# A change to a kernel

A Trainium2 kernel in raw Bass. Each change is traced through the code before it is run; then its result is given, and at the end why.

## The inputs

From the reference program:

~~~python
D_MODEL = 1024
BATCH = 1
SEQ = 256
DEPTH = 2
PLE_DIM = 256
FOX_HEADS = 8
FOX_HEAD_DIM = 64
FOX_WIDTH = FOX_HEADS * FOX_HEAD_DIM
Q_BLOCK = 128
POOL_WINDOWS = (2, 4, 8, 16)
POOL_GROUPS = 4
POOL_GROUP_DIM = 128
POOL_WIDTH = POOL_GROUPS * POOL_GROUP_DIM
GDN_HEADS = 4
GDN_HEAD_DIM = 128
GDN_WIDTH = GDN_HEADS * GDN_HEAD_DIM
GDN_CONV = 4
GDN_CHUNK = 64
N_BRANCHES = 3
IN_SPLITS = (3 * FOX_WIDTH, FOX_HEADS, POOL_WIDTH, 3 * GDN_WIDTH, GDN_HEADS, GDN_HEADS, GDN_WIDTH, N_BRANCHES * D_MODEL)
IN_WIDTH = sum(IN_SPLITS)
PEER_HEADS = 8
PEER_KEYS = 128
PEER_N_EXPERTS = PEER_KEYS * PEER_KEYS
PEER_QUERY_DIM = 256
PEER_HALF = PEER_QUERY_DIM // 2
PEER_TOPK = 16
PEER_TOKEN_BLOCK = 128
DEEPNORM_ALPHA = (2 * DEPTH) ** 0.25
DEEPNORM_BETA = (8 * DEPTH) ** -0.25
LN_EPS = 1e-5
RMS_EPS = 1e-6
L2_EPS = 1e-6
kernel_name = "hybrid_fox_pool_gdn_peer_deepnorm"
_drawn_inputs = setup_inputs
def setup_inputs(seed: int = 0) -> dict:
    key = jax.random.key(seed)
    ks = jax.random.split(key, 26)
    f32 = jnp.float32
    nrm = lambda k, shape, s: jax.random.normal(k, shape, f32) * s
    dt = jnp.exp(jax.random.uniform(ks[9], (DEPTH, GDN_HEADS), f32, math.log(1e-3), math.log(1e-1)))
    return {
        "x": nrm(ks[0], (BATCH, SEQ, D_MODEL), 1.0),
        "p": nrm(ks[1], (DEPTH, BATCH, SEQ, PLE_DIM), 1.0),
        "w_in": nrm(ks[2], (DEPTH, D_MODEL, IN_WIDTH), D_MODEL ** -0.5),
        "fox_fb": 3.0 + nrm(ks[3], (DEPTH, FOX_HEADS), 0.5),
        "pool_w": nrm(ks[4], (DEPTH, POOL_GROUPS, POOL_GROUP_DIM, POOL_GROUP_DIM), POOL_GROUP_DIM ** -0.5),
        "pool_scale": 1.0 + nrm(ks[5], (DEPTH, POOL_WIDTH), 0.1),
        "gdn_conv": nrm(ks[6], (DEPTH, GDN_CONV, 1, 3 * GDN_WIDTH), GDN_CONV ** -0.5),
        "gdn_a_log": jnp.log(jax.random.uniform(ks[7], (DEPTH, GDN_HEADS), f32, 1.0, 16.0)),
        "gdn_dt_bias": dt + jnp.log(-jnp.expm1(-dt)),
        "gdn_norm": 1.0 + nrm(ks[8], (DEPTH, GDN_HEAD_DIM), 0.05),
        "w_branch": nrm(ks[10], (DEPTH, N_BRANCHES, FOX_WIDTH, D_MODEL), FOX_WIDTH ** -0.5),
        "w_out": nrm(ks[11], (DEPTH, D_MODEL, D_MODEL), D_MODEL ** -0.5 * DEEPNORM_BETA),
        "ln1_g": 1.0 + nrm(ks[12], (DEPTH, D_MODEL), 0.05),
        "ln1_b": nrm(ks[13], (DEPTH, D_MODEL), 0.02),
        "peer_wq": nrm(ks[14], (DEPTH, D_MODEL, PEER_HEADS * PEER_QUERY_DIM), D_MODEL ** -0.5),
        "peer_k1": nrm(ks[15], (DEPTH, PEER_HEADS, PEER_KEYS, PEER_HALF), PEER_HALF ** -0.5),
        "peer_k2": nrm(ks[16], (DEPTH, PEER_HEADS, PEER_KEYS, PEER_HALF), PEER_HALF ** -0.5),
        "peer_u": nrm(ks[17], (DEPTH, PEER_N_EXPERTS, D_MODEL), D_MODEL ** -0.5),
        "peer_v": nrm(ks[18], (DEPTH, PEER_N_EXPERTS, D_MODEL), DEEPNORM_BETA),
        "ple_gate": nrm(ks[19], (DEPTH, D_MODEL, D_MODEL), D_MODEL ** -0.5),
        "ple_proj": nrm(ks[20], (DEPTH, PLE_DIM, D_MODEL), PLE_DIM ** -0.5 * DEEPNORM_BETA),
        "ln2_g": 1.0 + nrm(ks[21], (DEPTH, D_MODEL), 0.05),
        "ln2_b": nrm(ks[22], (DEPTH, D_MODEL), 0.02),
    }
def setup_inputs(seed=0):
    import zlib
    import numpy as np
    out = dict(_drawn_inputs(seed))
    spreads = {}
    factors = {}
    for name, (base, spread) in spreads.items():
        noise = np.random.default_rng([zlib.crc32(name.encode()), seed]).standard_normal(out[name].shape)
        drawn = base * np.exp(spread * noise) if base else spread * noise
        out[name] = __import__('jax').numpy.asarray(drawn.astype(out[name].dtype))
    for name, factor in factors.items():
        out[name] = (out[name] * factor).astype(out[name].dtype)
    return out
~~~

## The kernel

This version passes the check below. Parts that the changes do not touch are left out, as marked.

~~~python
import itertools
from contextlib import ExitStack
import numpy as np
import concourse.bass as bass
from concourse import mybir
F32 = mybir.dt.float32
F32R = mybir.dt.float32r
U32 = mybir.dt.uint32
ALU = mybir.AluOpType
ACT = mybir.ActivationFunctionType
AX_X = mybir.AxisListType.X
P = 128
D = 1024
KT = D // P
T = 256
NB = T // P
DEPTH = 2
PLE = 256
FH, FD = 8, 64
GH, GD = 4, 128
CHUNK = 64
WINDOWS = (2, 4, 8, 16)
CONV = 4
BW = 512
EH, KEYS, TOPK = 8, 128, 16
NE = KEYS * KEYS
ALPHA = (2 * DEPTH) ** 0.25
LN_EPS, RMS_EPS, L2_EPS = 1e-5, 1e-6, 1e-6
MASKED = -1e30
LEVELS = 6
LEAD_RUNS = ((0, 2, 0, 8), (2, 6, 0, 2))
REST_RUNS = ((0, 1, 8, 8), (2, 2, 2, 3), (4, 1, 2, 1), (8, 8, 0, 1))
NLEAD = sum(n * w for _, n, _, w in LEAD_RUNS)
NCAND = NLEAD + sum(n * w for _, n, _, w in REST_RUNS)
PIECE = 1024
RAWS, HIS = 7, 6
C_ID, C_TRI, C_ONES, C_BTRI, C_AFTER, C_ZERO, C_CMASK = (i * P for i in range(7))
C_DMASK = 7 * P + 32
C_CID = C_DMASK + CHUNK
C_LEV = C_CID + CHUNK
C_BAND = C_LEV + LEVELS * CHUNK
C_IOTA = C_BAND + 3 * 4 * P
C_SIGN = C_IOTA + 64
NCONST = C_SIGN + 48
Q_CONV, Q_PSC, Q_NORM = 0, 48, 52
Q_BIAS, Q_ALOG = 56, 72
Q_WS = 80
Q_PW = Q_WS + KT * 16
Q_PT = Q_PW + 512
NPARAM = Q_PT + 2 * T
RING = 8
RANKS = EH * TOPK
AHEAD = 2
SELECT_LINKS = 27
HALF = TOPK // 2
ROW_LINKS = TOPK
# ... lines 57 to 67 left out
    def fs(b, hp):
        return [("fs", b, hp, j) for j in range(2)]
    def gate(n):
        return [[("gate", n, c, b) for b in range(2)] for c in range(2)]
    def br(n):
        return [[("br", n, c, b) for b in range(2)] for c in range(2)]
    halves = [("wide", i, j, b) for i in range(3) for j in range(4) for b in range(2)][3:]
    def gated(n):
        out = []
        for step in [halves.pop(0) for _ in range(n)]:
            out += [step] + ([("wide_out", step[1], step[3])] if step[2] == 3 and step[1] < 2 else [])
        return out
    def attend(k):
        out = [("shares", *divmod(k - 1, 4))] if 1 <= k < 9 else []
        out += [("fo", *divmod(k - 3, 4))] if k >= 3 else []
        out += [("pt", *divmod(k - 2, 4))] if 2 <= k < 10 else []
        return out + (fs(*divmod(k, 4)) if k < 8 else [])
    def exponentials(k):
        return [("exps", *divmod(k, 4))] if k < 8 else []
# ... lines 87 to 118 left out
NO_BANK = {"outa", "wide", "wide_out", "late", "o", "shares", "exps", "softplus", "onorm", "stats", "ln1", "ln2", "select", "texp", "wqh", "pgw", "row", "experts"}
STEPS = steps()
def rows_later(kinds, rows):
    out, held = [], []
    first = STEPS.index(("wqh", 1, 0))
# ... lines 124 to 134 left out
def first_products(L):
    turns = [[("hT", b, q) for q in range(2)] for b in range(2)]
    def products(b, js):
        return [("poolw", b, j) for j in js]
    if L:
        first = products(0, (0, 1)) + turns[1] + products(0, (2, 3)) + products(1, (0, 1)) + [("smallT",)] + products(1, (2, 3))
    else:
        first = turns[0] + turns[1]
        for j in range(4):
            first += products(0, (j,)) + products(1, (j,)) + [("smallT",)] * (j == 1)
    return first + STEPS[STEPS.index(("small", 0)):]
PE_STEPS = [first_products(L) for L in range(DEPTH)]
ACT_STEPS = rows_later(("wq", "sc", "pp", "pg"), 1)
DVE_STEPS = rows_later(("pg",), 2)
FILLS = [s for s in STEPS if s[0] not in NO_BANK]
NBANK = 6
# ... lines 151 to 179 left out
GROUPS = group_list()
GROUP_OF = {step: i for i, g in enumerate(GROUPS) for step in g[0]}
PIECES = [(i, j) for i, g in enumerate(GROUPS) for j in range(len(g[2]))]
SPLIT_PIECES = [(i, j) for i, j in PIECES if GROUPS[i][1]]
QUERY_PIECES = [[(GROUP_OF[("wq", hd // 2, hd % 2) if hd else ("wq0", 0)], j) for j in range(2)] for hd in range(EH)]
KEY_PIECES = [(GROUP_OF["sc", 0, 1], j) for j in range(2)]
PROJECTION_PIECES = [(GROUP_OF["pp", 0, 0], j) for j in range(2)]
EXTRAS = QUERY_PIECES[4] + QUERY_PIECES[5] + PROJECTION_PIECES
EXTRAS += QUERY_PIECES[3] + QUERY_PIECES[6] + QUERY_PIECES[7] + QUERY_PIECES[1] + QUERY_PIECES[2] + QUERY_PIECES[0] + KEY_PIECES
RING_PIECES = [piece for piece in PIECES if piece not in EXTRAS]
COUNTED = [(i, j) for i, j in RING_PIECES if GROUPS[i][2][j] is None]
def dense_splits(lo):
    order = [i for i, g in enumerate(GROUPS) if g[1]]
    at = {}
# ... lines 194 to 206 left out
SPLIT_AT = dense_splits(False)
LO_SPLIT_AT = dense_splits(True)
def build(nc, x, weights, params, lnrows, consts, experts, cum_rows, out):
    with ExitStack() as ctx:
        def sb(name, cols, dt=F32):
            return ctx.enter_context(nc.sbuf_tensor(name, [P, cols], dt))
        def sem(name):
            return ctx.enter_context(nc.semaphore(name))
# ... lines 215 to 218 left out
        def two_ways(name, cols):
            with nc.sbuf_tensor(name + "_r", [P, cols], F32R) as rounded:
                pass
            return sb(name, cols), rounded
# ... lines 223 to 232 left out
        def at(off, n):
            return arena[:, off:off + n]
# ... lines 235 to 264 left out
        DT = at(5120, 512).rearrange("p (b n) -> p b n", b=2)
        osq = at(20492, 512)
        rr = at(1024, 2048).rearrange("p (b d) -> p b d", b=2)
        slots = [at(2 * D * i, 2 * D) for i in range(4)] + [at(21516 + 2 * D * i, 2 * D) for i in range(2)]
        slots += [at(15680, 2 * D), cst[:, C_DMASK:C_DMASK + 2 * D]]
        qpT = at(20320, 1024).rearrange("p (k t) -> p k t", k=4)
        base = at(8192, 2048).rearrange("p (b d) -> p b d", b=2)
        scs_flat = at(10240, 4096)
        scs = scs_flat.rearrange("p (b l n) -> p b l n", b=2, l=16)
        sl = at(14336, 256).rearrange("p (s n) -> p s n", s=2)
        tv = at(14592, 32).rearrange("p (s k) -> p s k", s=2)
        tif = at(14624, 32).rearrange("p (s k) -> p s k", s=2)
        cand, candi = at(14656, NCAND), at(14720, NCAND)
        top, posf, idxf, texp = (at(14784 + 16 * i, 16) for i in range(4))
        eq = at(14848, TOPK * NCAND).rearrange("p (k c) -> p k c", k=TOPK)
        diag = at(17760, 512).rearrange("p (i n) -> p i n", i=4)
        emb_gate = at(18272, 2048).rearrange("p (b d) -> p b d", b=2)
        tiu = sb("tiu", 32, U32)[:, :].rearrange("p (s k) -> p s k", s=2)
        posu = sb("posu", TOPK, U32)
        idxu = sb("idxu", NB * RANKS, U32)
        stage = sb("stage", 16, U32)
        wts = sb("wts", NB * RANKS)
        wst, dots, gel, gw = sb("wst", 16), sb("dots", 16), sb("gel", 16), sb("gw", 16)
        tsum, trec = sb("tsum", 1), sb("trec", 1)
        smallT = at(6656, T)
        cumT = at(6656, T)
        sm = sb("sm", 32)[:, :].rearrange("p (b n) -> p b n", b=2)
        spy, spe, spu, spl, spz, spd = (sb(f"sp{i}", 24)[:, :].rearrange("p (b n) -> p b n", b=2) for i in range(6))
        logs = sb("logs", 24)[:, :].rearrange("p (b n) -> p b n", b=2)
        spb, beta = sb("spb", 8)[:, :].rearrange("p (b n) -> p b n", b=2), sb("beta", 8)[:, :].rearrange("p (b n) -> p b n", b=2)
        aexp = sb("aexp", 4)
        cneg = sb("cneg", 24)[:, :].rearrange("p (b n) -> p b n", b=2)
        cpos, ecum = (sb(n, 16)[:, :].rearrange("p (b n) -> p b n", b=2) for n in ("cpos", "ecum"))
        glast, egl = (sb(n, 16)[:, :].rearrange("p (b n) -> p b n", b=2) for n in ("glast", "egl"))
        ssq, rsq = (sb(n, 16)[:, :].rearrange("p (b n) -> p b n", b=2) for n in ("ssq", "rsq"))
        rs2 = sb("rs2", 24)[:, :].rearrange("p (i n) -> p i n", i=6)
        fmax, fsum, frs = (sb(n, 16)[:, :].rearrange("p (b n) -> p b n", b=2) for n in ("fmax", "fsum", "frs"))
        oss, ors = (sb(n, 8)[:, :].rearrange("p (b n) -> p b n", b=2) for n in ("oss", "ors"))
        bst, mv, rstd = sb("bst", 12), sb("mv", 2), sb("rstd", 1)
        bst1 = sb("bst1", 12 * NB)[:, :].rearrange("p (b n) -> p b n", b=NB)
        psum = ctx.enter_context(nc.psum_tensor("psum", [P, NBANK, 512], F32))
        acc = ctx.enter_context(nc.psum_tensor("acc", [P, D], F32))
# ... lines 307 to 311 left out
        after = cst[:, C_AFTER:C_AFTER + P]
# ... lines 313 to 316 left out
        def lev(i):
            return cst[:, C_LEV + i * CHUNK:C_LEV + (i + 1) * CHUNK]
        def band(kind, g):
            return cst[:, C_BAND + (4 * kind + g) * P:][:, 0:P]
        def heads(ap, n=GH):
            return ap.rearrange("p (h d) -> p h d", h=n)
        def over(ap, n):
            return ap.unsqueeze(2).broadcast_to([ap.shape[0], ap.shape[1], n])
        def each(ap, n):
            return ap.unsqueeze(1).broadcast_to([ap.shape[0], n, ap.shape[1]])
        ident_in, consts_in, consts_back, out_sent = sem("ident_in"), sem("consts_in"), sem("consts_back"), sem("out_sent")
        x_in = [sem(f"x_in{b}") for b in range(NB)]
        params_in, ln_in = sem("params_in"), sem("ln_in")
        piece_in = [sem(f"piece_in{i}") for i in range(RAWS)]
        extra_in = [sem(f"extra_in{i}") for i in range(len(EXTRAS))]
        piece_used, w_hi_ready = sem("piece_used"), sem("w_hi_ready")
        w_lo_ready, pool_lo_ready = sem("w_lo_ready"), sem("pool_lo_ready")
        act_hi_ready, small_hi_ready, small_lo_ready = (sem(n) for n in ("act_hi_ready", "small_hi_ready", "small_lo_ready"))
        bank_filled = [sem(f"bank_filled{i}") for i in range(NBANK)]
        bank_drained = [sem(f"bank_drained{i}") for i in range(NBANK)]
        dve_step, act_step = sem("dve_step"), sem("act_step")
        sp_neg, sp_exp, sp_one, sp_ln, logs_ready = (sem(n) for n in ("sp_neg", "sp_exp", "sp_one", "sp_ln", "logs_ready"))
        ecum_ready, dt_ready, conv_ready, silu_ready = (sem(n) for n in ("ecum_ready", "dt_ready", "conv_ready", "silu_ready"))
        sq_ready, ss_ready, rs_ready = (sem(n) for n in ("sq_ready", "ss_ready", "rs_ready"))
        u_init, x1_ready, x_ready = (sem(n) for n in ("u_init", "x1_ready", "x_ready"))
        fmax_ready, fexp_ready = sem("fmax_ready"), sem("fexp_ready")
        cum_out, ckeys_in, cdiag_in, cmask_added = (sem(n) for n in ("cum_out", "ckeys_in", "cdiag_in", "cmask_added"))
        shares_ready = sem("shares_ready")
        vnew_ready, o_filled, o_ready = (sem(n) for n in ("vnew_ready", "o_filled", "o_ready"))
        oss_ready, ors_ready, on_ready = (sem(n) for n in ("oss_ready", "ors_ready", "on_ready"))
        merged_ready, var_ready, rstd_ready = (sem(n) for n in ("merged_ready", "var_ready", "rstd_ready"))
        h1_half, h1_ready, h2_ready = sem("h1_half"), sem("h1_ready"), sem("h2_ready")
        top_ready, texp_ready, idx_ready, wts_ready = (sem(n) for n in ("top_ready", "texp_ready", "idx_ready", "wts_ready"))
        slot_in = [sem(f"slot_in{i}") for i in range(RING)]
        wide_filled, wide_drained, late_ready = (sem(n) for n in ("wide_filled", "wide_drained", "late_ready"))
        idx_staged, wts_staged = sem("idx_staged"), sem("wts_staged")
        dot_ready, dot_used, diag_ready, row_used = (sem(n) for n in ("dot_ready", "dot_used", "diag_ready", "row_used"))
        acc_filled, acc_drained, base_ready = sem("acc_filled"), sem("acc_drained"), sem("base_ready")
        acc_half, h2_half = sem("acc_half"), sem("h2_half")
        def gate_of(n, c, b):
            return gates[:, n % 2, b, c * 512:(c + 1) * 512] if n + c else first_gate[:, b, :]
        def place(L, step):
            n = L * len(FILLS) + FILLS.index(step)
            return n % NBANK, n // NBANK
        def bank(L, step):
            return psum[:, place(L, step)[0], :]
        def filled(L, step):
            b, use = place(L, step)
            return bank_filled[b], use + 1
        def drained(L, step):
            b, use = place(L, step)
            return bank_drained[b], use + 1
        def dense_consts(L):
            return (consts_back, 16 * L) if L else (consts_in, 16)
        def landed(L, n):
            return slot_in[n % RING], 16 * (L * NB * RANKS // RING + n // RING + 1)
        def new_values(L, n):
            return (vnew_ready, 3 * L + n) if n else drained(L, ("uv", 0))
        def half_rows(c):
            return slice(c * CHUNK, (c + 1) * CHUNK)
        def loaded(L, piece):
            if piece in EXTRAS:
                return extra_in[EXTRAS.index(piece)], 16 * (L + 1)
            n = L * len(RING_PIECES) + RING_PIECES.index(piece)
            return piece_in[n % RAWS], 16 * (n // RAWS + 1)
# ... lines 382 to 394 left out
        def extra_free(L, piece):
            e = EXTRAS.index(piece)
            if e < HIS:
                return used(L, SPLIT_PIECES[e - HIS])
            if piece in KEY_PIECES:
                return filled(L, ("out", 1, 1))
            if piece in QUERY_PIECES[7]:
                return drained(L, ("br", 0, 0, 1))
            if piece in QUERY_PIECES[6]:
                return filled(L, ("oT", 1))
            return filled(L, ("br", 2, 1, 1) if piece in QUERY_PIECES[0] else ("vn", 1, 1))
        def hi_slot(L, e):
            return (split_number(L, SPLIT_PIECES[e - HIS])) % HIS
        def used(L, piece):
            step = GROUPS[piece[0]][2][piece[1]]
            if step and step[0] == "wide":
                return wide_filled, NB * (3 * L + step[1]) + 2
            if step is None:
                return piece_used, L * len(COUNTED) + COUNTED.index(piece) + 1
            return filled(L, step)
        def raw_slot(L, piece):
            return (L * len(RING_PIECES) + RING_PIECES.index(piece)) % RAWS
        def split_number(L, piece):
            return L * len(SPLIT_PIECES) + SPLIT_PIECES.index(piece)
        def lo_ready(L, piece):
            if L and piece in POOL_LO:
                return pool_lo_ready, (L - 1) * len(POOL_LO) + POOL_LO.index(piece) + 1
            passed = sum(split_number(l, p) < split_number(L, piece) for l in range(1, L + 1) for p in POOL_LO)
            return w_lo_ready, split_number(L, piece) + 1 - passed
        def split_at(L, step):
            return [(L, piece) for piece in SPLIT_AT.get(step, ())]
        def last_rows(L):
            return row_used, RING + (L + 1) * NB * RANKS - 4
        POOL_LO = [(0, 1), (0, 3)]
        def first_group(L):
            return [(L, (0, j)) for j in range(len(GROUPS[0][2]))] if L < DEPTH else []
        HI_STEPS = [st for st in FILLS if st[0] in ("hT", "mT", "poolmix", "fo", "oT")]
        def hi_count(L, step):
            return L * len(HI_STEPS) + HI_STEPS.index(step) + 1
        def split_target(step):
            kind = step[0]
            if kind in ("hT", "mT"):
                _, b, q = step
                return [hT[:, i, 4 * q:4 * q + 4, b * P:(b + 1) * P] for i in range(2)]
            if kind == "poolmix":
                return [brT[:, 0, i, 2 * step[1]:2 * step[1] + 2, :] for i in range(2)]
            b = step[1]
            if kind == "fo":
                return [brT[:, 1, i, step[2], b * P:(b + 1) * P] for i in range(2)]
            return [brT[:, 0, i, :, b * P:(b + 1) * P] for i in range(2)]
        block = ctx.enter_context(nc.Block())
        @block.sync
        def _(sp):
# ... lines 448 to 458 left out
            for n, (L, i, piece) in enumerate(stream):
                if L and i == 0:
                    sp.wait_ge(*last_rows(L - 1))
                for extra in ahead.get(i, ()):
                    sp.wait_ge(*extra_free(L, extra))
                    cols = 3 * 2 * P if extra == KEY_PIECES[1] else PIECE
                    sp.dma_start(extra_home(L, extra)[:, 0:cols], weights[L * len(PIECES) + PIECES.index(extra)][:, 0:cols]).then_inc(extra_in[EXTRAS.index(extra)], 16)
                if n >= RAWS:
                    old, _, last = stream[n - RAWS]
# ... lines 468 to 470 left out
                cols = 2 * P if GROUPS[piece[0]][0][0][0] == "sc" else PIECE
                sp.dma_start(raw[:, n % RAWS, 0:cols], weights[L * len(PIECES) + PIECES.index(piece)][:, 0:cols]).then_inc(piece_in[n % RAWS], 16)
            sp.wait_ge(h2_ready, (DEPTH - 1) * NB + 1)
            sp.dma_start(out[0:P, :], h[:, 0, :]).then_inc(out_sent, 16)
# ... lines 475 to 480 left out
        def _(pool):
# ... lines 482 to 484 left out
            for L in range(DEPTH):
                for step in STEPS:
                    kind = step[0]
                    if step == ("hT", 0, 0):
                        pool.wait_ge(small_hi_ready, L + 1)
                        nc.gpsimd.tensor_tensor(w_small[:, 1, :], par[:, Q_WS:Q_WS + KT * 16], w_small[:, 0, :].bitcast(F32), ALU.subtract).then_inc(small_lo_ready, 1)
                        if L == 0:
                            pool.wait_ge(consts_in, 16)
# ... lines 493 to 495 left out
                    if step == ("gbc", 1):
# ... lines 497 to 502 left out
                        pool.wait_ge(cdiag_in, 16 * (L + 1))
                        nc.gpsimd.tensor_tensor(cdiag, cdiag, each(cmask, FH), ALU.add).then_inc(cmask_added, 1)
                        pool.wait_ge(ckeys_in, 16 * (L + 1))
                        nc.gpsimd.tensor_tensor(ckeys[:, :, P:T], ckeys[:, :, P:T], each(cmask, FH), ALU.add).then_inc(cmask_added, 1)
                    if kind == "y" and step[2] and step[1] < LEVELS - 1:
                        pool.wait_ge(*dense_consts(L))
                        for b in range(2):
                            pool.wait_ge(*filled(L, ("y", step[1], b)))
                        for b in range(2):
                            nc.gpsimd.tensor_tensor(heads(Xm[:, b, :]), heads(lt[:, b, :]), each(lev(step[1] + 1), GH), ALU.mult).then_inc(x_ready, 1)
                    if step == ("mT", 0, 0):
                        pool.wait_ge(*filled(L, ("pt", 1, 3)))
                        pool.dma_start(lnr[:, :], lnrows[L, 0]).then_inc(ln_in, 16)
                    if step == ("select", 0):
                        pool.wait_ge(h1_ready, NB * (L + 1))
                        pool.dma_start(lnr[:, :], lnrows[L, 1]).then_inc(ln_in, 16)
                    if kind == "row":
                        _, r, i = step
                        n = r * TOPK + i
                        if i % HALF == 0:
                            pool.wait_ge(idx_ready, 2 * (L * NB * EH + r) + i // HALF + 1)
                        if n in (5, 6, 7):
                            pool.wait_ge(*filled(L, (("wq0", 1), ("wq", 0, 1), ("wq", 1, 0))[n - 5]))
                        pool.wait_ge(row_used, L * NB * RANKS + n + 1)
                        nc.gpsimd.indirect_dma_start(
                            slots[n % RING][:, :], None, experts[:, :],
                            bass.IndirectOffsetOnAxis(idxu[:, n:n + 1], 0)).then_inc(slot_in[n % RING], 16)
                    if kind == "experts":
                        b = step[1]
                        n0 = (L * NB + b) * RANKS
                        with pool.Fori(0, EH) as r:
                            for i in range(TOPK):
                                pool.wait_ge(row_used, r * TOPK + (n0 + i + 1))
                                pool.nop(nofuse=True)
                                if i % HALF == 0:
                                    pool.wait_ge(idx_ready, r * 2 + (2 * (L * NB + b) * EH + i // HALF + 1))
                                    pool.nop(nofuse=True)
                                if i % RING == 0:
                                    nc.gpsimd.tensor_copy(stage[:, i:i + RING], idxu[:, bass.ds(r * TOPK + (b * RANKS + i), RING)]).then_inc(idx_staged, 1)
                                    pool.wait_ge(idx_staged, r * 2 + (L * 2 * EH + i // RING + 1))
                                    pool.nop(nofuse=True)
                                nc.gpsimd.indirect_dma_start(
                                    slots[i % RING][:, :], None, experts[:, :],
                                    bass.IndirectOffsetOnAxis(stage[:, i:i + 1], 0)).then_inc(slot_in[i % RING], 16)
                    if kind == "ln2" and step[1] == 1 and L + 1 < DEPTH:
                        pool.wait_ge(*filled(L, ("pp", 1, 1)))
                        pool.wait_ge(*last_rows(L))
                        pool.dma_start(par[:, :], params[L + 1]).then_inc(params_in, 16)
                        for piece in POOL_LO:
                            n, s = split_number(L + 1, piece), raw_slot(L + 1, piece)
                            pool.wait_ge(w_hi_ready, n + 1)
                            nc.gpsimd.tensor_tensor(w_lo[:, s, :], raw[:, s, :], w_hi[:, n % HIS, :].bitcast(F32), ALU.subtract).then_inc(pool_lo_ready, 1)
                        pool.wait_ge(acc_filled, NB * (L + 1))
                        pool.dma_start(cst[:, C_DMASK:C_DMASK + 2 * D], consts[:, C_DMASK:C_DMASK + 2 * D]).then_inc(consts_back, 16)
        @block.tensor
        def _(pe):
            mm, tp = nc.tensor.matmul, nc.tensor.transpose
            pe.wait_ge(ident_in, 16)
            def split(L, g, j):
                n = split_number(L, (g, j))
                pe.wait_ge(*lo_ready(L, (g, j)))
                return w_hi[:, n % HIS, :], w_lo[:, raw_slot(L, (g, j)), :]
            def whole(L, g, j):
                pe.wait_ge(*loaded(L, (g, j)))
                return extra_home(L, (g, j)) if (g, j) in EXTRAS else raw[:, raw_slot(L, (g, j)), :]
            def read(L, g, j, last):
                if GROUPS[g][2][j] is None:
                    last.then_inc(piece_used, 1)
            def mm3(dst, left, right, start, stop):
                mm(dst, left[0], right[0], start=start, stop=False)
                mm(dst, left[0], right[1], start=False, stop=False)
                return mm(dst, left[1], right[0], start=False, stop=stop)
            def token_major(L, g, pieces, src, blocks, kt, uses, first=None):
                for j in pieces:
                    w = split(L, g, j)
                    for ps, b in blocks:
                        for i in range(2):
                            k = 2 * (j - (pieces[0] if first is None else first)) + i
                            last = mm3(ps, [src[:, i2, k, b * P:(b + 1) * P] for i2 in range(2)], [x[:, i * 512:(i + 1) * 512] for x in w], k == 0, k == kt - 1)
                        if j == pieces[-1]:
                            ends[b] = last
                    if uses and j != pieces[-1]:
                        read(L, g, j, last)
            def first_query(L, ps, b):
                for i in range(2):
                    w = whole(L, GROUP_OF["wq0", b], i)
                    for k in range(KT):
                        if i == 0 and k % 4 == 0:
                            pe.wait_ge(*drained(L, ("h1T", b, k // 4)))
                        last = mm(ps[:, i * P:(i + 1) * P], w[:, k * P:(k + 1) * P], h1w[:, k, b * P:(b + 1) * P], start=k == 0, stop=k == KT - 1)
                return last
            def query_half(L, g, ps, i):
                w = whole(L, g, i)
                for k in range(KT):
                    last = mm(ps[:, i * T:(i + 1) * T], w[:, k * P:(k + 1) * P], h1w[:, k, :], start=k == 0, stop=k == KT - 1)
                read(L, g, i, last)
                return last
            def feature_half(L, g, ps, j, i):
                w = split(L, g, j)
                for k in range(KT):
                    last = mm3(ps[:, i * T:(i + 1) * T], [x[:, k * P:(k + 1) * P] for x in w], [hT[:, i2, k, :] for i2 in range(2)], k == 0, k == KT - 1)
                read(L, g, j, last)
                return last
            def feature_major(L, g, ps, p):
                feature_half(L, g, ps, 2 * p, 0)
                return feature_half(L, g, ps, 2 * p + 1, 1)
            def gate_piece(L, g, j, ps, b):
                w = split(L, g, j)
                for i in range(2):
                    k = 2 * j + i
                    ends[b] = mm3(ps, [hT[:, i2, k, b * P:(b + 1) * P] for i2 in range(2)], [x[:, i * 512:(i + 1) * 512] for x in w], k == 0, k == KT - 1)
                if b:
                    read(L, g, j, ends[b])
            def embedding_piece(L, g, j, blocks):
                w = whole(L, g, j)
                for ps, b in blocks:
                    for i in range(2):
                        k = 2 * j + i
                        ends[b] = mm(ps, h1w[:, k, b * P:(b + 1) * P], w[:, i * 512:(i + 1) * 512], start=k == 0, stop=k == KT - 1)
                read(L, g, j, ends[1])
            def turn(L, b, q):
                bk, use = place(L, ("hT", b, q))
                if use:
                    pe.wait_ge(bank_drained[bk], use)
                if L:
                    pe.wait_ge(h2_ready, (L - 1) * NB + b + 1)
                else:
                    pe.wait_ge(x_in[b], 16)
                for j in range(4):
                    last = tp(psum[:, bk, j * P:(j + 1) * P], h[:, b, (4 * q + j) * P:(4 * q + j + 1) * P], ident)
                last.then_inc(bank_filled[bk], 1)
            ends = [None, None]
            def across(L, banks, left, right, swap, width=CHUNK):
                for hd in range(GH):
                    cs = slice(hd * CHUNK, (hd + 1) * CHUNK)
                    for b in range(2):
                        for c in range(2):
                            rows, made = half_rows(c), half_rows(1 - c if swap[b] else c)
                            at_b = b * T if width == CHUNK else 0
                            to = slice(at_b + hd * width, at_b + (hd + 1) * width)
                            yield mm(bank(L, banks[b])[made, to], left[rows, b, cs], right(rows, b, cs), start=True, stop=True)
# ... lines 644 to 684 left out
            for L in range(DEPTH):
                for step in PE_STEPS[L]:
# ... lines 687 to 704 left out
                    if kind == "row":
                        _, r, i = step
                        n = r * TOPK + i
                        if n == 0:
                            if L:
                                pe.wait_ge(h2_ready, L * NB)
                            pe.wait_ge(wide_drained, NB * 3 * (L + 1))
                        pe.wait_ge(diag_ready, L * NB * RANKS + n + 2)
                        for c in range(2):
                            last = mm(acc[:, c * 512:(c + 1) * 512], diag[:, i % 4, :], slots[n % RING][:, D + c * 512:D + (c + 1) * 512], start=n == 0, stop=n == RANKS - 1)
                        last.then_inc(acc_filled if n == RANKS - 1 else row_used, 1)
                        if n == RANKS - 1:
                            pe.wait_ge(acc_filled, L * NB + 1)
                            pe.sem_inc(row_used, 1)
                        continue
                    if kind == "experts":
                        b = step[1]
                        n0 = (L * NB + b) * RANKS
                        pe.wait_ge(acc_drained, L + 1)
                        pe.wait_ge(base_ready, L * NB + 2)
                        for c in range(2):
                            mm(acc[:, c * 512:(c + 1) * 512], ident, base[:, 1, c * 512:(c + 1) * 512], start=True, stop=False)
                        def weigh(r, i, ends):
                            pe.wait_ge(diag_ready, r * TOPK + (n0 + i + 2))
                            pe.nop(nofuse=True)
                            for c in range(2):
                                last = mm(acc[:, c * 512:(c + 1) * 512], diag[:, i % 4, :], slots[i % RING][:, D + c * 512:D + (c + 1) * 512], start=False, stop=ends)
                                if ends and c == 0:
                                    last.then_inc(acc_half, 1)
                            last.then_inc(acc_filled if ends else row_used, 1)
                        with pe.Fori(0, EH - 1) as r:
                            for i in range(TOPK):
                                weigh(r, i, False)
                        for i in range(TOPK):
                            if i == 3 and L + 1 < DEPTH:
                                for q in range(2):
                                    turn(L + 1, 0, q)
                            weigh(EH - 1, i, i == TOPK - 1)
                        pe.wait_ge(acc_filled, L * NB + b + 1)
                        pe.sem_inc(row_used, 1)
                        continue
                    if kind == "wqh":
                        bk, use = place(L, ("wq",) + step[1:])
                        pe.wait_ge(bank_drained[bk], use)
                        query_half(L, GROUP_OF[("wq",) + step[1:]], psum[:, bk, :], 0)
                        continue
                    if kind == "pgw":
                        _, c, j = step
                        blocks = []
                        for b in range(2):
                            bk, use = place(L, ("pg", c, b))
                            if j == 0:
                                pe.wait_ge(bank_drained[bk], use)
                            blocks.append((psum[:, bk, :], b))
                        embedding_piece(L, GROUP_OF["pg", c, 0], j, blocks)
                        if j == 3:
# ... lines 761 to 989 left out
        def _(act):
            AC = nc.scalar.activation
            links = [0]
            def link(ins, r=None):
                links[0] += 1
                ins.then_inc(act_step, 1)
                act.wait_ge(act_step, links[0] if r is None else r * ROW_LINKS + links[0])
                if r is not None:
                    act.nop(nofuse=True)
            def silu(L, u):
                act.wait_ge(conv_ready, 3 * L + u + 1)
                AC(cT[:, 4 * u:4 * u + 4, :], cT[:, 4 * u:4 * u + 4, :], ACT.Silu).then_inc(silu_ready, 1)
            def roots():
                nc.scalar.preload_act_table_set("natural_log_exp_and_others")
            def inv_sqrt(dst, src, tmp, ready):
                link(AC(tmp, src, ACT.Ln))
                AC(dst, tmp, ACT.Exp, scale=-0.5).then_inc(ready, 1)
            def split_hi(L, piece):
                n = split_number(L, piece)
                act.wait_ge(*loaded(L, piece))
                if n >= HIS:
                    m = n - HIS
                    act.wait_ge(*used(m // len(SPLIT_PIECES), SPLIT_PIECES[m % len(SPLIT_PIECES)]))
                    e = m % len(SPLIT_PIECES) - len(SPLIT_PIECES) + HIS
                    if e >= 0:
                        act.wait_ge(*used(m // len(SPLIT_PIECES), EXTRAS[e]))
                AC(w_hi[:, n % HIS, :], raw[:, raw_slot(L, piece), :], ACT.Copy).then_inc(w_hi_ready, 1)
            def columns_hi(L, b, q):
                hi, _ = split_target(("hT", b, q))
                act.wait_ge(*filled(L, ("hT", b, q)))
                AC(hi, bank(L, ("hT", b, q)).rearrange("p (k t) -> p k t", k=4), ACT.Copy).then_inc(act_hi_ready, 1)
            act.sem_inc(dot_used, TOPK)
            for L in range(DEPTH):
                for step in ACT_STEPS:
# ... lines 1024 to 1073 left out
                    if kind == "o":
# ... lines 1075 to 1077 left out
                        made = bank(L, ("vn", b, c))[CHUNK:P, :]
                        AC(om[rows, b, :], made, ACT.Copy).then_inc(o_ready, 1)
                        act.wait_ge(o_ready, 4 * L + 2 * b + c + 1)
                        act.sem_inc(drained(L, ("vn", b, c))[0], 1)
# ... lines 1082 to 1099 left out
                    if kind == "row":
# ... lines 1101 to 1103 left out
                        if i == 0:
                            act.wait_ge(wts_ready, g0 + r + 1)
                        act.wait_ge(dot_ready, n0 + n + 1)
                        AC(gel[:, i:i + 1], dots[:, i:i + 1], ACT.Gelu).then_inc(dot_used, 1)
                        act.wait_ge(dot_used, n0 + n + 1 + TOPK)
                        link(AC(gw[:, i:i + 1], gel[:, i:i + 1], ACT.Copy, scale=wts[:, n:n + 1]))
                        act.wait_ge(row_used, n0 + n + RING - 3)
                        AC(diag[:, i % 4, :], ident, ACT.Copy, scale=gw[:, i:i + 1]).then_inc(diag_ready, 1)
                        if i in ((6, 13) if r == 0 else (12,)):
# ... lines 1113 to 1115 left out
                    if kind == "experts":
# ... lines 1117 to 1119 left out
                        def head(r, beside, looped=True):
                            act.wait_ge(wts_ready, r + (g0 + 1))
                            act.nop(nofuse=True)
                            AC(wst[:, :], wts[:, bass.ds(r * TOPK + b * RANKS, TOPK)], ACT.Copy).then_inc(wts_staged, 1)
                            act.wait_ge(wts_staged, r + (L * EH + 1))
                            act.nop(nofuse=True)
                            for i in range(TOPK):
                                act.wait_ge(dot_ready, r * TOPK + (n0 + i + 1))
                                act.nop(nofuse=True)
                                AC(gel[:, i:i + 1], dots[:, i:i + 1], ACT.Gelu).then_inc(dot_used, 1)
                                act.wait_ge(dot_used, r * TOPK + (n0 + i + 1 + TOPK))
                                act.nop(nofuse=True)
                                link(AC(gw[:, i:i + 1], gel[:, i:i + 1], ACT.Copy, scale=wst[:, i:i + 1]), r if looped else None)
                                act.wait_ge(row_used, r * TOPK + (n0 + i + RING - 3))
                                act.nop(nofuse=True)
                                AC(diag[:, i % 4, :], ident, ACT.Copy, scale=gw[:, i:i + 1]).then_inc(diag_ready, 1)
# ... lines 1136 to 1271 left out
        def _(dve):
            TT, TS, STT, CP = nc.vector.tensor_tensor, nc.vector.tensor_scalar, nc.vector.scalar_tensor_tensor, nc.vector.tensor_copy
            links = [0]
            def link(ins, r=None):
                links[0] += 1
                ins.then_inc(dve_step, 1)
                dve.wait_ge(dve_step, links[0] if r is None else r * SELECT_LINKS + links[0])
                if r is not None:
                    dve.nop(nofuse=True)
            def numbers(L, g, half, n, r):
                ks = slice(half * HALF, (half + 1) * HALF)
                link(CP(posf[:, ks], posu[:, ks]), r)
                link(TT(eq[:, ks, 0:n], each(cst[:, C_IOTA:C_IOTA + n], HALF), over(posf[:, ks], n), ALU.is_equal), r)
                yield
                link(TT(eq[:, ks, 0:n], eq[:, ks, 0:n], each(candi[:, 0:n], HALF), ALU.mult), r)
                yield
                link(nc.vector.tensor_reduce(idxf[:, ks], eq[:, ks, 0:n], AX_X, ALU.add), r)
                TS(idxu[:, bass.ds(g * TOPK + half * HALF, HALF)], idxf[:, ks], float(L * NE), None, ALU.add).then_inc(idx_ready, 1)
            def sides(ks, of, r):
                for s in range(2):
# ... lines 1292 to 1302 left out
            def sums(runs, col, r):
                for a, n, c, w in runs:
                    for dst, src in ((cand, tv), (candi, tif)):
                        o_ = dst[:, col:col + n * w].rearrange("p (n w) -> p n w", n=n)
                        last = TT(o_, over(src[:, 0, a:a + n], w), each(src[:, 1, c:c + w], n), ALU.add)
                    col += n * w
                link(last, r)
            def select_head(L, g, r=None):
# ... lines 1311 to 1340 left out
                link(nc.vector.reciprocal(trec[:, :], tsum[:, :]), r)
                TS(wts[:, bass.ds(g * TOPK, TOPK)], texp, trec[:, 0:1], None, ALU.mult).then_inc(wts_ready, 1)
            def statistics(src, whole=None):
                nc.vector.bn_stats(bst[:, 0:6], src[:, 0:512])
                if whole:
                    dve.wait_ge(*whole)
                link(nc.vector.bn_stats(bst[:, 6:12], src[:, 512:1024]))
                yield
                yield from variance(bst[:, :])
            def variance(parts):
                link(nc.vector.bn_aggr(mv[:, :], parts))
                TS(mv[:, 1:2], mv[:, 1:2], LN_EPS, None, ALU.add).then_inc(var_ready, 1)
                yield
            def norm(src, r, b, n, ready, half=None):
                link(STT(r, src, mv[:, 0:1], lnr[:, 0:D], ALU.subtract, ALU.mult))
                yield
                dve.wait_ge(rstd_ready, n)
                if half:
                    STT(h[:, b, 0:512], r[:, 0:512], rstd[:, 0:1], lnr[:, D:D + 512], ALU.mult, ALU.add).then_inc(half, 1)
                    STT(h[:, b, 512:D], r[:, 512:D], rstd[:, 0:1], lnr[:, D + 512:2 * D], ALU.mult, ALU.add).then_inc(ready, 1)
                else:
                    STT(h[:, b, :], r, rstd[:, 0:1], lnr[:, D:2 * D], ALU.mult, ALU.add).then_inc(ready, 1)
            def split_lo(L, piece):
                n, s = split_number(L, piece), raw_slot(L, piece)
                dve.wait_ge(w_hi_ready, n + 1)
                TT(w_lo[:, s, :], raw[:, s, :], w_hi[:, n % HIS, :].bitcast(F32), ALU.subtract).then_inc(w_lo_ready, 1)
            def columns_lo(L, b, q):
                step = ("hT", b, q)
                hi, lo = split_target(step)
                dve.wait_ge(act_hi_ready, hi_count(L, step))
                TT(lo, bank(L, step).rearrange("p (k t) -> p k t", k=4), hi.bitcast(F32), ALU.subtract).then_inc(bank_drained[place(L, step)[0]], 1)
            dve.sem_inc(diag_ready, 1)
            for L in range(DEPTH):
                for step in DVE_STEPS:
# ... lines 1375 to 1468 left out
                    if kind == "row":
                        _, r, i = step
                        n = r * TOPK + i
                        if i == 0:
                            choose = itertools.chain(select_head(L, 1), select_head(L, AHEAD)) if r == 0 else select_head(L, r + AHEAD)
                        dve.wait_ge(dot_used, L * NB * RANKS + n + 1)
                        dve.wait_ge(*landed(L, n))
                        slot = slots[n % RING]
# ... lines 1477 to 1491 left out
                    if kind == "experts":
                        b = step[1]
                        n0 = (L * NB + b) * RANKS
                        def head(r, beside, looped):
# ... lines 1496 to 1500 left out
                            for i in range(TOPK):
                                dve.wait_ge(dot_used, r * TOPK + (n0 + i + 1))
                                dve.wait_ge(slot_in[i % RING], r * 32 + (n0 // RING + i // RING + 1) * 16)
                                dve.nop(nofuse=True)
                                nc.vector.tensor_tensor_reduce(slots[i % RING][:, 0:D], slots[i % RING][:, 0:D], h[:, b, :], 1.0, 0.0, ALU.mult, ALU.add, dots[:, i:i + 1]).then_inc(dot_ready, 1)
                                next(choose, None)
                                if i == 5 and beside == "columns":
# ... lines 1508 to 1574 left out
                    elif kind == "tr":
                        _, k3, b = step
                        if k3 < 2:
# ... lines 1578 to 1580 left out
                            link(nc.vector.tensor_reduce(ssq[:, b, cols], heads(sq), AX_X, ALU.add))
                            TS(ssq[:, b, cols], ssq[:, b, cols], L2_EPS, None, ALU.add).then_inc(ss_ready, 1)
                            if k3 == 0:
                                dve.wait_ge(ecum_ready, L * NB + b + 1)
# ... lines 1585 to 1629 left out
                    elif kind == "vn":
                        _, b, c = step
                        if b + c:
                            rows = half_rows(c)
                            dve.wait_ge(*drained(L, ("uv", b)))
                            dve.wait_ge(*filled(L, step))
                            TT(vnew[rows, b, :], vnew[rows, b, :], ps[0:CHUNK, :], ALU.add).then_inc(vnew_ready, 1)
                    elif kind == "dS":
                        _, b, c = step
# ... lines 1639 to 1709 left out
    def own(m):
        return np.where(r < CHUNK, m[:, :CHUNK], m[:, CHUNK:])
# ... lines 1712 to 1725 left out
def k_tiles(w):
    k, n = w.shape
    return w.reshape(k // P, P, n).transpose(1, 0, 2).reshape(P, -1)
def kernel(x, p, w_in, fox_fb, pool_w, pool_scale, gdn_conv, gdn_a_log, gdn_dt_bias, gdn_norm, w_branch, w_out,
# ... lines 1730 to 1748 left out
    for L in range(DEPTH):
        def put(step, w, by_tile=False):
            g = GROUP_OF[step]
            n = L * len(PIECES) + PIECES.index((g, 0))
            for j in range(len(GROUPS[g][2])):
                pieces[n + j] = k_tiles(w[:, j * P:(j + 1) * P]) if by_tile else k_tiles(w[j * 2 * P:(j + 1) * 2 * P])
# ... lines 1755 to 1786 left out
    experts = np.concatenate([peer_u.reshape(DEPTH * NE, D), peer_v.reshape(DEPTH * NE, D)], 1)
# ... lines 1788 to 1790 left out
    args = [nc.dram_tensor(n + "_dram", a.shape, F32, kind="ExternalInput").ap() for n, a in arrays.items()]
    cum_rows = nc.dram_tensor("cum_dram", (DEPTH, FH, T), F32, kind="Internal").ap()
    out = nc.dram_tensor("out_dram", (T, D), F32, kind="ExternalOutput").ap()
# ... lines 1794 to 1797 left out
~~~

## The check

Each version is built for the chip and then run in the instruction-level simulator with its race detector on. The run must end, and the outputs must be finite and agree with the reference within bounds. A version can fail by a data race, a semaphore race, a deadlock, NaN or inf, wrong values, a read of memory that it has not written, or a refusal by the build. The simulator fills memory that was never written with NaN and refuses most reads of bytes that still belong to an earlier tile.

## Change 1, to the kernel above

~~~diff
--- before.py
+++ after.py
@@ -282,7 +282,7 @@
         tiu = sb("tiu", 32, U32)[:, :].rearrange("p (s k) -> p s k", s=2)
         posu = sb("posu", TOPK, U32)
         idxu = sb("idxu", NB * RANKS, U32)
-        stage = sb("stage", 16, U32)
+        stage, halves = sb("stage", 16, U32), sb("halves", 4, U32)
         wts = sb("wts", NB * RANKS)
         wst, dots, gel, gw = sb("wst", 16), sb("dots", 16), sb("gel", 16), sb("gw", 16)
         tsum, trec = sb("tsum", 1), sb("trec", 1)
@@ -353,6 +353,8 @@
         dot_ready, dot_used, diag_ready, row_used = (sem(n) for n in ("dot_ready", "dot_used", "diag_ready", "row_used"))
         acc_filled, acc_drained, base_ready = sem("acc_filled"), sem("acc_drained"), sem("base_ready")
         acc_half, h2_half = sem("acc_half"), sem("h2_half")
+        halves_ready = sem("halves_ready")
+        down_in = [sem(f"down_in{i}") for i in range(2)]
         def gate_of(n, c, b):
             return gates[:, n % 2, b, c * 512:(c + 1) * 512] if n + c else first_gate[:, b, :]
         def place(L, step):
@@ -530,20 +532,36 @@
                     if kind == "experts":
                         b = step[1]
                         n0 = (L * NB + b) * RANKS
-                        with pool.Fori(0, EH) as r:
+                        def fetch(r, i, cols, rows, at_rows, landed_in):
+                            pool.wait_ge(row_used, r * TOPK + (n0 + i + 1))
+                            pool.nop(nofuse=True)
+                            if i % HALF == 0:
+                                pool.wait_ge(idx_ready, r * 2 + (2 * (L * NB + b) * EH + i // HALF + 1))
+                                pool.nop(nofuse=True)
+                            if i % RING == 0:
+                                nc.gpsimd.tensor_copy(stage[:, i:i + RING], idxu[:, bass.ds(r * TOPK + (b * RANKS + i), RING)]).then_inc(idx_staged, 1)
+                                pool.wait_ge(idx_staged, r * 2 + (L * 2 * EH + i // RING + 1))
+                                pool.nop(nofuse=True)
+                            nc.gpsimd.indirect_dma_start(
+                                slots[i % RING][:, cols], None, rows, bass.IndirectOffsetOnAxis(at_rows, 0)).then_inc(landed_in, 16)
+                        split = (TOPK - 2, TOPK - 1)
+                        sides_of = experts.rearrange("n (s d) -> (n s) d", s=2)
+                        with pool.Fori(0, EH - 1) as r:
                             for i in range(TOPK):
-                                pool.wait_ge(row_used, r * TOPK + (n0 + i + 1))
-                                pool.nop(nofuse=True)
-                                if i % HALF == 0:
-                                    pool.wait_ge(idx_ready, r * 2 + (2 * (L * NB + b) * EH + i // HALF + 1))
-                                    pool.nop(nofuse=True)
-                                if i % RING == 0:
-                                    nc.gpsimd.tensor_copy(stage[:, i:i + RING], idxu[:, bass.ds(r * TOPK + (b * RANKS + i), RING)]).then_inc(idx_staged, 1)
-                                    pool.wait_ge(idx_staged, r * 2 + (L * 2 * EH + i // RING + 1))
-                                    pool.nop(nofuse=True)
-                                nc.gpsimd.indirect_dma_start(
-                                    slots[i % RING][:, :], None, experts[:, :],
-                                    bass.IndirectOffsetOnAxis(stage[:, i:i + 1], 0)).then_inc(slot_in[i % RING], 16)
+                                fetch(r, i, slice(0, 2 * D), experts[:, :], stage[:, i:i + 1], slot_in[i % RING])
+                        for i in range(TOPK):
+                            if i == RING:
+                                pool.wait_ge(idx_ready, 2 * (L * NB + b + 1) * EH)
+                                ends_at = idxu[:, NB * RANKS - 2:NB * RANKS]
+                                nc.gpsimd.tensor_scalar(halves[:, 0:2], ends_at, 2.0, None, ALU.mult).then_inc(halves_ready, 1)
+                                nc.gpsimd.tensor_scalar(halves[:, 2:4], ends_at, 2.0, 1.0, ALU.mult, ALU.add).then_inc(halves_ready, 1)
+                            if i < split[0]:
+                                fetch(EH - 1, i, slice(0, 2 * D), experts[:, :], stage[:, i:i + 1], slot_in[i % RING])
+                            else:
+                                pool.wait_ge(halves_ready, 2 * (L + 1))
+                                fetch(EH - 1, i, slice(0, D), sides_of, halves[:, i % 2:i % 2 + 1], slot_in[i % RING])
+                        for i in split:
+                            fetch(EH - 1, i, slice(D, 2 * D), sides_of, halves[:, 2 + i % 2:3 + i % 2], down_in[i % 2])
                     if kind == "ln2" and step[1] == 1 and L + 1 < DEPTH:
                         pool.wait_ge(*filled(L, ("pp", 1, 1)))
                         pool.wait_ge(*last_rows(L))
@@ -739,6 +757,8 @@
                             if i == 3 and L + 1 < DEPTH:
                                 for q in range(2):
                                     turn(L + 1, 0, q)
+                            if i >= TOPK - 2:
+                                pe.wait_ge(down_in[i % 2], 16 * (L + 1))
                             weigh(EH - 1, i, i == TOPK - 1)
                         pe.wait_ge(acc_filled, L * NB + b + 1)
                         pe.sem_inc(row_used, 1)
~~~

### Trace

1. Hunks in order.
 - `halves`, a [128, 4] U32 SBUF tensor, is added beside `stage`.
 - Semaphores `halves_ready` and `down_in[0..1]` are added.
 - The Pool "experts" branch becomes a `fetch` helper and a `Fori(0, EH - 1)` loop, followed by an unrolled last trip at r=7. There, rows i=14 and 15 arrive as two 1024-column halves through `sides_of`. The first half counts on `slot_in[6]`/`slot_in[7]`, the second on `down_in[0]`/`down_in[1]`.
 - PE's last trip waits on `down_in[i % 2]` before `weigh` for i=14 and 15.

2. Loop arithmetic. RANKS is 128, TOPK 16, RING 8, HALF 8. "row" steps end block 0 at n=127, and PE's "experts" branch uses `base[:, 1, ...]`, so "experts" runs with b=1, once per layer. For L=0, n0=128. The old loop's trip r=7 used `idx_staged` target 14 + 0 + 1 = 15 at i=0 and 16 at i=8. `fetch(7, ...)` passes a Python integer and gives the same 15 and 16. The `idx_ready` targets at r=7 are 14+16+1 = 31 and 32. The `row_used` target is 112+128+i+1 = 241+i, as before. For r=0 and a middle r=3 the body is word for word the old one. The waits of the removed block are all present in `fetch`.

3. Index values. `idxu[:, 254:256]` is read. Head 7 of block 1 occupies columns 128+112 = 240 to 255, so 254 and 255 are rows i=14 and 15. The multiply by 2.0 and add of 1.0 act on numbers below DEPTH*NE = 32768, so the results stay at or below 65535. The Trainium skill says Vector arithmetic is fp32 and that the ordinary GpSimd elementwise path also computes in fp32; integers of this size are exact. `halves[:, 0:2]` holds 2e and `halves[:, 2:4]` holds 2e+1. For i=14, `i % 2` is 0, so columns 0 and 2; for i=15, columns 1 and 3.

4. Is the table view right? `experts` is the concatenation of `peer_u` and `peer_v` along columns: each row is 1024 of u, then 1024 of v. `"n (s d) -> (n s) d"` with s=2 is contiguous, so row 2e is u and row 2e+1 is v. The destinations match: columns 0:D take u, D:2D take v. `slots[6]` and `slots[7]` are sliced in the free dimension only, 128 partitions each.

5. Is `idxu` read before it is written? DVE writes it with `.then_inc(idx_ready, 1)`, two per head. Through block 1 of layer L that makes 32(L+1) increments. The wait `2 * (L * NB + b + 1) * EH` is 2*(2L+2)*8 = 32(L+1): 32, then 64. It asks for every head of this layer, which is exactly what i=8 asked for in the old trip. It stands ahead of the `row_used` wait for i=8, but head selection runs rows ahead (`AHEAD = 2`), and the old i=0 already needed 31, so the earlier position does not wait on a Pool action that comes later.

6. Pool to Pool through SBUF: the descriptor generator reads `halves` that Pool has just written. `pool.wait_ge(halves_ready, 2 * (L + 1))` precedes both up halves, and the down halves follow later on the same queue. Two increments per layer give 2 and 4, so the wait needs both operations. No third increment can satisfy it early. `halves` lies in SBUF, so GpSimd may read and write it; one tensor input and two immediates form an ordinary `tensor_scalar`, in the argument order already used by `TS`.

7. Overwrite of `halves` in layer 1. The readers in layer 0 are the four DMAs. The up ones reach DVE through `slot_in`, the down ones reach PE through `down_in`, and PE's final increments feed `row_used`, on which Pool waits throughout layer 1 before it reaches the new `tensor_scalar`. That chain orders the write after the read.

8. Counts on `slot_in[6]`. DVE waits for `r * 32 + (n0 // RING + i // RING + 1) * 16`: at r=7, L=0, i=14 it is 224 + (16+1+1)*16 = 512. Slot 6 receives 16 arrivals in block 0 and 16 in block 1, 32*16 = 512. The up half adds one 16, and the down half adds to another semaphore, so the count does not run ahead. Layer 1's `landed` value 16*(32 + n//8 + 1) also holds.

9. Could PE read columns D:2D before v lands? DVE's `tensor_tensor_reduce` uses only `[:, 0:D]`, and so can legitimately start on the up half. PE's matmul reads `D + c * 512`, up to 2D. For i=14 it waits `down_in[0] >= 16 * (L + 1)`, for i=15 `down_in[1]`: 16 in layer 0, 32 in layer 1, one DMA per semaphore per layer. The full 16 is what the skill's DMA page requires for landed data. No two DMAs in flight share a `down_in`. Nothing else reads the down halves in the printed code.

10. Could a down half overwrite row i=6 or 7 while PE still reads it? `fetch` waits `row_used` 255 for i=14 and 256 for i=15 at L=0. With the starting offset of RING implied by `last_rows`, row n frees its slot at n+1+8: block row 118 (n=246) gives 255, row 119 gives 256. DVE's in-place write to 0:D of the same slot touches other columns, so up product and down arrival do not overlap.

11. Is there a cycle? Pool issues up 14, up 15, down 14, down 15. Up 15 needs row i=7 of the last trip weighed; rows 0 to 13 need no `down_in`. PE stops at i=14 only after weighing 13. ACT's diag wait for i=14 needs row 10. The down fetches repeat waits that the up fetches have passed, and 14%8 and 15%8 are nonzero, so they issue no staging copy. PE therefore gets its increments.

12. Slot memory is shared with other data: slot 6 lies at 15680, slot 7 over `cst` from `C_DMASK`. The consts reload waits `acc_filled` NB*(L+1), after PE has used both down halves. Slot 6 spans 15680 to 17728, below `diag` at 17760. Uses in the left-out `extra_home` and `head` cannot be checked; any writer of these bytes already had to follow PE's read of D:2D, which now follows `down_in`. `last_rows` stops four rows short and so covers slots 0 to 3 only, whose fetches are unchanged.

13. Build. Growth is 16 bytes per partition. Three semaphores join roughly 116 printed ones, below 256 before any reservation. The local names `split` and `halves` do not reach PE's own `split` nor the earlier list in `steps`. Whether the indirect form limits a table to fewer than 65536 rows is not stated by the Trainium skill; the offset itself lives in a U32 column.

14. No fault was found. The riskiest new access is PE's read of columns D:2D for rows 14 and 15, closed by `pe.wait_ge(down_in[i % 2], 16 * (L + 1))`; the index path is closed by the `halves_ready` wait. The forecast is a pass, with the builder's handling of the rearranged table as the remaining doubt.

Verdict before the run: it passes the check (chance of passing: 83 in 100).

### Result

The version passed the check. It also gave the right result on a Trainium2 chip.

## Why change 1 passed

A near version was refused by the build:

~~~text
AssertionError: indirect_dma_start: the indexed AP [[2048, 32768], [1, 1024]] (in_ when in_offset is given, out when out_offset is given) must be contiguous. The chip reads each indexed row at base + index * (product of the sizes after the offset axis) and ignores the AP's strides. Index a contiguous view instead, for example flatten the tensor and multiply the indices by the real row stride.
  line 1804, in kernel: build(nc, *args, cum_rows, out)
  line 481, in build: @block.gpsimd
  line 552, in _: fetch(EH - 1, i, whole_row if i < TOPK - 2 else up, slot_in[i % RING])
  line 544, in fetch: nc.gpsimd.indirect_dma_start(
~~~

From that version to this one (the hunks that bear on the fault; 2 others are left out):

~~~diff
--- before.py
+++ after.py
@@ -532,5 +533,5 @@
                         b = step[1]
                         n0 = (L * NB + b) * RANKS
-                        def fetch(r, i, cols, landed_in):
+                        def fetch(r, i, cols, rows, at_rows, landed_in):
                             pool.wait_ge(row_used, r * TOPK + (n0 + i + 1))
                             pool.nop(nofuse=True)
@@ -543,14 +544,23 @@
                                 pool.nop(nofuse=True)
                             nc.gpsimd.indirect_dma_start(
-                                slots[i % RING][:, cols], None, experts[:, cols],
-                                bass.IndirectOffsetOnAxis(stage[:, i:i + 1], 0)).then_inc(landed_in, 16)
-                        whole_row, up, down = slice(0, 2 * D), slice(0, D), slice(D, 2 * D)
+                                slots[i % RING][:, cols], None, rows, bass.IndirectOffsetOnAxis(at_rows, 0)).then_inc(landed_in, 16)
+                        split = (TOPK - 2, TOPK - 1)
+                        sides_of = experts.rearrange("n (s d) -> (n s) d", s=2)
                         with pool.Fori(0, EH - 1) as r:
                             for i in range(TOPK):
-                                fetch(r, i, whole_row, slot_in[i % RING])
+                                fetch(r, i, slice(0, 2 * D), experts[:, :], stage[:, i:i + 1], slot_in[i % RING])
                         for i in range(TOPK):
-                            fetch(EH - 1, i, whole_row if i < TOPK - 2 else up, slot_in[i % RING])
-                        for i in (TOPK - 2, TOPK - 1):
-                            fetch(EH - 1, i, down, down_in[i % 2])
+                            if i == RING:
+                                pool.wait_ge(idx_ready, 2 * (L * NB + b + 1) * EH)
+                                ends_at = idxu[:, NB * RANKS - 2:NB * RANKS]
+                                nc.gpsimd.tensor_scalar(halves[:, 0:2], ends_at, 2.0, None, ALU.mult).then_inc(halves_ready, 1)
+                                nc.gpsimd.tensor_scalar(halves[:, 2:4], ends_at, 2.0, 1.0, ALU.mult, ALU.add).then_inc(halves_ready, 1)
+                            if i < split[0]:
+                                fetch(EH - 1, i, slice(0, 2 * D), experts[:, :], stage[:, i:i + 1], slot_in[i % RING])
+                            else:
+                                pool.wait_ge(halves_ready, 2 * (L + 1))
+                                fetch(EH - 1, i, slice(0, D), sides_of, halves[:, i % 2:i % 2 + 1], slot_in[i % RING])
+                        for i in split:
+                            fetch(EH - 1, i, slice(D, 2 * D), sides_of, halves[:, 2 + i % 2:3 + i % 2], down_in[i % 2])
                     if kind == "ln2" and step[1] == 1 and L + 1 < DEPTH:
                         pool.wait_ge(*filled(L, ("pp", 1, 1)))
~~~

The easiest place to break was the half-row gather. In the near version `fetch` gave `experts[:, cols]` as the table, so the up half was `[[2048, 32768], [1, 1024]]`: 1024 values out of rows 2048 apart. The message states the deciding rule: the indexed AP must be contiguous, because the chip reads each row at base + index * (product of the sizes after the offset axis) and ignores the strides. With 1024 after the axis, index e would address base + 1024e, not 2048e. That refusal came at build, so its data was not run.

The passing version removes the strided operand. `experts.rearrange("n (s d) -> (n s) d", s=2)` is a contiguous 65536 by 1024 table, in which expert e's u side is row 2e and its v side row 2e+1. The two `tensor_scalar` lines write exactly those indices into `halves[:, 0:2]` and `halves[:, 2:4]`. The largest, 65535, is below 2^24, so the fp32 elementwise path keeps it exact.

Pool's `wait_ge(halves_ready, 2 * (L + 1))` holds the gathers until both index writes are complete. PE's `down_in` wait, which the printed hunks do not touch, keeps the matmul off the v half until its 16 increments have arrived.

The trace in hindsight. The forecast was right. Step 4 decided it: the rearranged table is contiguous, with u at row 2e and v at row 2e+1; steps 3 and 6 add that the indices are exact and written before use. Step 13's doubt, whether a table of 65536 rows is allowed, is settled by the pass and the correct chip run. Step 12 could not check uses in `extra_home` and `head`, and step 5's remark that selection runs ahead leans on partly left-out DVE lines; the pass shows no fault there in this version. Step 4 did not state the rule that strides are ignored, which only the message supplies.

To carry over. When an indirect gather is narrowed to part of each row, check that the indexed table is still a contiguous view. If the table is flattened, check that the indices are scaled to the new row length and are waited for before use.
